# A change to a kernel

A Trainium2 kernel in Tile. Each change is traced through the code before it is run; then its result is given, and at the end why.

## The inputs

From the reference program:

~~~python
D_MODEL = 2048
BATCH = 1
SEQ = 256
DEPTH = 1
MEM_LEN = 256
N_BRANCH = 4
MIX_WIDTH = D_MODEL // 4
NSA_HEAD_DIM = 64
NSA_HEADS = MIX_WIDTH // NSA_HEAD_DIM
NSA_KV_GROUPS = 2
NSA_GQA = NSA_HEADS // NSA_KV_GROUPS
NSA_N_BRANCH = 3
NSA_CMP_LEN = 32
NSA_CMP_STRIDE = 16
NSA_SEL_BLOCK = 64
NSA_N_SEL = 16
NSA_WINDOW = 512
NSA_Q_BLOCK = 128
NSA_FORCE_SCORE = 1e6
HGRN_HEAD_DIM = 128
HGRN_HEADS = MIX_WIDTH // HGRN_HEAD_DIM
HGRN_CHUNK = 64
HGRN_F_MIN = 1e-6
POOL_WINDOWS = (2, 4, 8, 16)
POOL_GROUPS = 4
POOL_GROUP_DIM = MIX_WIDTH // POOL_GROUPS
SG_CHUNK = 128
SG_HEADS = 4
SG_HEAD_DIM = MIX_WIDTH // SG_HEADS
X_HEADS = 4
X_HEAD_DIM = 128
X_WIDTH = X_HEADS * X_HEAD_DIM
D_FF = 5632
CONV_WIDTH = 3
LN_EPS = 1e-5
NEG_INF = -1e30
DEEPNORM_ALPHA = (2 * DEPTH) ** 0.25
DEEPNORM_BETA = (8 * DEPTH) ** -0.25
W_IN_COLS = sum(IN_SPLITS)
kernel_name = 'hybrid_nsa_hgrn2_pool_sgu_deepnorm'
~~~

The reference program's inputs, by name, type and shape:

~~~text
x: float32 [1, 256, 2048]
mem: float32 [1, 256, 2048]
w_in: float32 [1, 2048, 13080]
nsa_cmp_pos: float32 [1, 2, 32, 64]
nsa_cmp_w: float32 [1, 2, 32, 64, 64]
hgrn_lb_logits: float32 [1, 512]
hgrn_norm_g: float32 [1, 512]
pool_w: float32 [1, 4, 128, 128]
pool_scale: float32 [1, 512]
sg_ln_g: float32 [1, 512]
sg_ln_b: float32 [1, 512]
sg_w: float32 [1, 4, 128, 128]
sg_b: float32 [1, 4, 128]
w_branch: float32 [1, 4, 512, 2048]
w_mix_out: float32 [1, 2048, 2048]
ln_mix_g: float32 [1, 2048]
ln_mix_b: float32 [1, 2048]
mem_ln_g: float32 [2048]
mem_ln_b: float32 [2048]
xattn_q: float32 [1, 2048, 512]
xattn_k: float32 [1, 2048, 512]
xattn_v: float32 [1, 2048, 512]
xattn_o: float32 [1, 512, 2048]
ln_x_g: float32 [1, 2048]
ln_x_b: float32 [1, 2048]
ffn_in: float32 [1, 2048, 11264]
ffn_conv_w: float32 [1, 3, 5632]
ffn_conv_b: float32 [1, 5632]
ffn_out: float32 [1, 5632, 2048]
ln_ffn_g: float32 [1, 2048]
ln_ffn_b: float32 [1, 2048]
~~~

## The kernel

This version passes the check below.

~~~python
from contextlib import ExitStack
import numpy as np
import concourse.bass as bass
import concourse.tile as tile
from concourse import mybir
from concourse._compat import with_exitstack
F32 = mybir.dt.float32
F32R = mybir.dt.float32r
AF = mybir.ActivationFunctionType
ALU = mybir.AluOpType
AX = mybir.AxisListType
P = 128
T = 256
D = 2048
FF = 5632
EPS = 1e-5
ALPHA = 2.0 ** 0.25
NEG = -1e32
C_ID = 0
C_D0 = 128
C_D1 = 256
C_DC = 512
C_RM = 544
C_EPS = 545
C_MEMG = 546
C_MEMB = 562
C_MIXG = 578
C_MIXB = 594
C_LXG = 610
C_LXB = 626
C_PSC = 642
C_CW = 646
C_CB = 778
C_POS = 822
C_SEL = 886
C_END = 1014
def PLAN(v0):
    t = [3, 5, 7, 9] + [11, 12] + [13, 13, 14, 15, 15, 15] + [16, 16, 17, 17, 17, 17]
    return {v0 + i: v0 + a for i, a in enumerate(t)}
def PLAN2(v0):
    t = [15, 15, 15, 15, 15, 15, 17, 17, 18, 19, 20, 21]
    return {v0 + 6 + i: v0 + a for i, a in enumerate(t)}
FS = 6
WAIT2 = (5, 5)
LEVELS = (64, 32, 16, 8, 4, 2, 1)
CH_F, CH_Q, CH_I, CH_G = "hf", "hq", "hi", "hg"
@with_exitstack
def trunk_kernel(ctx: ExitStack, tc: tile.TileContext, A, out: bass.AP):
    nc = tc.nc
    ctx.enter_context(tc.manual_schedule())
    p_raw = ctx.enter_context(tc.tile_pool(name="raw", bufs=3))
    p_wh = ctx.enter_context(tc.tile_pool(name="wh", bufs=4))
    p_wl = ctx.enter_context(tc.tile_pool(name="wl", bufs=4))
    p_g = ctx.enter_context(tc.tile_pool(name="g", bufs=32))
    p_h = ctx.enter_context(tc.tile_pool(name="h", bufs=8))
    p_c = ctx.enter_context(tc.tile_pool(name="c", bufs=1))
    p_s = ctx.enter_context(tc.tile_pool(name="s", bufs=8))
    p_mm = ctx.enter_context(tc.tile_pool(name="mm", bufs=4, space=bass.MemoryType.PSUM))
    p_sd = ctx.enter_context(tc.tile_pool(name="sd", bufs=4, space=bass.MemoryType.PSUM))
    uid = [0]
    def nm(s):
        uid[0] += 1
        return f"{s}_{uid[0]}"
    def g_tile(shape, dt=F32, s="g"):
        return p_g.tile(shape, dt, tag="g", name=nm(s))
    def h_tile(shape, dt=F32, s="h"):
        return p_h.tile(shape, dt, tag="h", name=nm(s))
    def s_tile(n, s="s"):
        return p_s.tile([P, n], F32, tag=f"s{n}", name=nm(s))
    def mm_ps(s="mm"):
        return p_mm.tile([P, 512], F32, tag="mm", name=nm(s))
    def sd_ps(s="sd"):
        return p_sd.tile([P, 512], F32, tag="sd", name=nm(s))
    def rf(ap):
        return ap.bitcast(F32)
    V, S, G, PE = nc.vector, nc.scalar, nc.gpsimd, nc.tensor
    def split(h_out, l_out, src):
        S.copy(h_out, src)
        V.tensor_sub(l_out, src, rf(h_out))
    units = A["units"]
    st = {"dma": 0, "prep": 0}
    raws = {}
    preps = {}
    xraw = []
    XT = []
    def issue_x(k0, n):
        r = xraw[k0 // 4]
        nc.sync.dma_start(r[:, k0 % 4:k0 % 4 + n, :], A["xT"][:, k0:k0 + n, :])
    def issue_dma():
        u = st["dma"]
        if u >= len(units):
            return
        src, n = units[u]
        if u < 4:
            xraw.append(g_tile([P, 4, T], s="xtraw"))
        r = p_raw.tile([P, 4, n], F32, tag="raw", name=nm("raw"))
        rr = r.rearrange("p a n -> p (a n)")
        if u == 0:
            issue_x(0, 1)
            for q in range(4):
                nc.sync.dma_start(rr[:, q * n:(q + 1) * n], src[:, q * n:(q + 1) * n])
                if q < 3:
                    issue_x(q + 1, 1)
        else:
            if u < 4:
                issue_x(4 * u, 4)
            nc.sync.dma_start(rr, src)
        raws[u] = r
        st["dma"] += 1
    deep = 290
    spill = {i for i in range(8, deep) if i % 3 == 2}
    plan, plan2 = {}, {}
    def prep_one():
        i = st["prep"]
        u, hh = divmod(i, 2)
        if u >= len(units):
            return
        while st["dma"] <= u:
            issue_dma()
        n = units[u][1]
        r = raws[u]
        if i in spill:
            wh, wl = g_tile([P, 2, n], F32R, s="wh"), g_tile([P, 2, n], F32R, s="wl")
        else:
            wh = p_wh.tile([P, 2, n], F32R, tag="wh", name=nm("wh"))
            wl = p_wl.tile([P, 2, n], F32R, tag="wl", name=nm("wl"))
        if i < 8:
            x2 = g_tile([P, 2, 2, T], F32R, s="xT")
            XT.append(x2)
            step_ = 1 if i < 2 else 2
            for q in range(0, 2, step_):
                split(x2[:, q:q + step_, 0, :], x2[:, q:q + step_, 1, :], xraw[u][:, 2 * hh + q:2 * hh + q + step_, :])
                split(wh[:, q:q + step_, :], wl[:, q:q + step_, :], r[:, 2 * hh + q:2 * hh + q + step_, :])
        else:
            split(wh, wl, r[:, 2 * hh:2 * hh + 2, :])
        preps[i] = (wh, wl)
        st["prep"] += 1
        if hh == 1:
            del raws[u]
            issue_dma()
    cur = [0]
    def next_half(ahead=None):
        i = cur[0]
        cur[0] += 1
        if ahead is None:
            ahead = 4 if 8 <= i < deep - 4 else 2
        prep_to(plan.get(i, i + ahead))
        return preps.pop(i)
    def prep_to(i):
        while st["prep"] <= min(i, 2 * len(units) - 1):
            prep_one()
    active = []
    def step():
        for gen in list(active):
            try:
                next(gen)
            except StopIteration:
                active.remove(gen)
    def drain():
        while active:
            step()
    def tm_half(ps, X, hb, nk, w, t):
        wh, wl = w
        n = wh.shape[2]
        for j in range(2):
            first = hb == 0 and j == 0
            last = hb == nk // 2 - 1 and j == 1
            xh = X[hb][:, j, 0, t * P:(t + 1) * P]
            xl = X[hb][:, j, 1, t * P:(t + 1) * P]
            PE.matmul(ps[:, :n], xh, wh[:, j, :], start=first, stop=False)
            PE.matmul(ps[:, :n], xh, wl[:, j, :], start=False, stop=False)
            PE.matmul(ps[:, :n], xl, wh[:, j, :], start=False, stop=last)
    def skewed(parts, evac, keep=None):
        base = cur[0]
        ws = []
        for t in range(2):
            ps = keep[t] if keep else None
            for k, (X, hb, nk, ev) in enumerate(parts):
                if t == 0:
                    ws.append(next_half())
                if ps is None:
                    ps = mm_ps()
                tm_half(ps, X, hb, nk, ws[k], t)
                if ev is not None:
                    evac(ps, ev, t)
                    ps = None
                if t == 1:
                    prep_to(plan2.get(base + k, base + len(parts) + k))
                step()
    def chunk_tm(X, nk, evac):
        ps = [mm_ps(), mm_ps()]
        for hb in range(nk // 2):
            w = next_half()
            for t in range(2):
                tm_half(ps[t], X, hb, nk, w, t)
            if hb == nk // 2 - 1:
                evac(ps)
            step()
    def chunk_fm(X, nk, evac, alloc=None):
        ps = [(alloc or mm_ps)() for _ in range(4)]
        for hb in range(nk // 2):
            wh, wl = next_half()
            for c in range(4):
                for j in range(2):
                    first = hb == 0 and j == 0
                    last = hb == nk // 2 - 1 and j == 1
                    x2 = X[hb][:, j, :, :].rearrange("p a t -> p (a t)")
                    if first:
                        PE.matmul(ps[c], wh[:, j, c * P:(c + 1) * P], x2, start=True, stop=False)
                    PE.matmul(ps[c][:, :T], wl[:, j, c * P:(c + 1) * P], X[hb][:, j, 0, :], start=False, stop=False)
                    if not first:
                        PE.matmul(ps[c], wh[:, j, c * P:(c + 1) * P], x2, start=False, stop=last)
            if hb == nk // 2 - 1:
                evac(ps)
            step()
    def fm_sum(dst, ps, scale=1.0, shape=None):
        tmp = h_tile([P, T], s="fmt")
        S.activation(tmp, ps[:, T:], AF.Copy, scale=scale)
        src, t2 = ps[:, :T], tmp[:, :]
        if shape is not None:
            src, t2 = shape(src), shape(t2)
        V.scalar_tensor_tensor(dst, src, scale, t2, op0=ALU.mult, op1=ALU.add)
    cst = p_c.tile([P, C_END], F32, tag="cst", name="cst")
    ident = cst[:, C_ID:C_ID + P]
    eps = cst[:, C_EPS:C_EPS + 1]
    def consts():
        while st["dma"] < 4:
            yield
        nc.sync.dma_start(cst, A["cst"])
    def load(name, shape, s, pool=g_tile):
        t_ = pool(shape, s=s)
        G.dma_start(t_, A[name])
        return t_
    def load_row(name, n, s, pool=h_tile):
        t_ = pool([P, n], s=s)
        G.dma_start(t_, A[name].partition_broadcast(P))
        return t_
    BR = {}
    def br_alloc(n):
        BR[n] = [g_tile([P, 2, 2, T], F32R, s=f"br{n}") for _ in range(2)]
    done = set()
    hg = {}
    def hg_f(ps):
        fs = g_tile([P, 2, 512], s="hgf")
        for t in range(2):
            S.activation(fs[:, t, :], ps[t], AF.Sigmoid)
        hg["f"] = fs
    def hg_q(ps):
        hg["qk"] = [g_tile([P, 4, 2, P], s="qk") for _ in range(2)]
        for h in range(4):
            tmp = h_tile([P, T], s="fmt")
            S.copy(tmp, ps[h][:, T:])
            for t in range(2):
                V.tensor_add(hg["qk"][t][:, h, 1, :], ps[h][:, t * P:(t + 1) * P], tmp[:, t * P:(t + 1) * P])
        hg["q_ok"] = True
    def hg_i(ps):
        iv = g_tile([P, 2, 512], s="hgi")
        for t in range(2):
            S.copy(iv[:, t, :], ps[t])
        hg["i"] = iv
    def hg_g(ps):
        sg = g_tile([P, 2, 512], s="hgs")
        ng = load_row("norm_g", 512, "ng")
        for t in range(2):
            S.activation(sg[:, t, :], ps[t], AF.Silu)
            V.tensor_mul(sg[:, t, :], sg[:, t, :], ng)
        hg["sg"] = sg
    def hgrn():
        while st["dma"] < 5:
            yield
        lg = h_tile([P, 512], s="lg")
        nc.sync.dma_start(lg, A["lb_logits"].partition_broadcast(P))
        lbt = h_tile([P, 512], s="lb")
        oml = h_tile([P, 512], s="oml")
        hgm_raw = g_tile([P, 1024], s="hgmr")
        nc.sync.dma_start(hgm_raw, A["hgM"][:, 0:1024])
        hgm_raw2 = h_tile([P, 512], s="hgmr2")
        nc.sync.dma_start(hgm_raw2, A["hgM"][:, 640:1152])
        yield
        V.tensor_sub(lbt, lg, lg)
        S.activation(lbt, lbt, AF.Exp)
        yield
        V.reciprocal(oml, lbt)
        yield
        V.tensor_mul(lbt, lbt, oml)
        V.tensor_sub(lbt, lbt, lbt)
        V.tensor_scalar(oml, lbt, -1.0, 1.0, op0=ALU.mult, op1=ALU.add)
        hgm = g_tile([P, 1024], F32R, s="hgm")
        G.tensor_copy(hgm, hgm_raw)
        hgm2 = h_tile([P, 512], F32R, s="hgm2")
        G.tensor_copy(hgm2, hgm_raw2)
        hmask = load("hgmask", [P, 8, P], "hmask")
        yield
        while "f" not in hg:
            yield
        fs = hg["f"]
        lf = g_tile([P, 2, 512], s="lf")
        for t in range(2):
            f = fs[:, t, :]
            V.tensor_mul(f, f, oml)
            V.tensor_add(f, f, lbt)
            V.tensor_scalar(f, f, 1e-6, None, op0=ALU.max)
            S.activation(lf[:, t, :], f, AF.Ln)
            V.tensor_scalar(f, f, -1.0, 1.0, op0=ALU.mult, op1=ALU.add)
            yield
        lh = g_tile([P, 2, 512], F32R, s="lh")
        ll = g_tile([P, 2, 512], F32R, s="ll")
        for t in range(2):
            split(lh[:, t, :], ll[:, t, :], lf[:, t, :])
            yield
        while "q_ok" not in hg:
            yield
        qk = hg["qk"]
        for t in range(2):
            pt = sd_ps()
            for h in range(4):
                PE.transpose(pt[:, h * P:(h + 1) * P], fs[:, t, h * P:(h + 1) * P], ident)
            S.copy(qk[t][:, :, 0, :], pt.rearrange("p (h t) -> p h t", h=4))
            yield
        at = {}
        xs = {}
        def stage_a(h, t):
            x = g_tile([P, 8, P], s="X")
            for q in range(2):
                pe = sd_ps()
                for k, w in enumerate((lh, ll)):
                    c0 = t * P + q * 512
                    lhsT = w[:, t, h * P:(h + 1) * P]
                    rhs = hgm[:, c0:c0 + 512] if c0 + 512 <= 1024 else hgm2
                    PE.matmul(pe, lhsT, rhs, start=k == 0, stop=k == 1)
                S.activation(x[:, 4 * q:4 * q + 4, :], pe.rearrange("p (l t) -> p l t", l=4), AF.Exp)
            b = qk[t][:, h, :, :]
            ci, l0 = (0, 1) if t == 0 else (7, 0)
            V.tensor_mul(x[:, ci, :], x[:, ci, :], b[:, t, :])
            for n, m in enumerate(LEVELS):
                v = bass.AP(tensor=b.tensor, offset=b.offset, ap=[list(b.ap[0]), [2 * m, P // (2 * m)], [P + m, 2], [1, m]])
                xv = x[:, l0 + n, :].rearrange("p (b two m) -> p b two m", two=2, m=m)
                V.tensor_tensor(xv, xv, v, op=ALU.mult)
            xs[h, t] = (x, ci, l0)
        def stage_b(h, t):
            x, ci, l0 = xs[h, t]
            pm = g_tile([P, 8, P], s="Pm")
            for q in range(2):
                pp = sd_ps()
                for r in range(4):
                    n = 4 * q + r
                    o = pp[:, r * P:(r + 1) * P]
                    if n < 7:
                        PE.matmul(o, x[:, l0 + n, :], x[:, l0 + n, :], start=True, stop=True)
                    else:
                        PE.matmul(o, qk[t][:, h, 0, :], qk[t][:, h, 1, :], start=True, stop=True)
                V.tensor_mul(pm[:, 4 * q:4 * q + 4, :], pp.rearrange("p (l t) -> p l t", l=4), hmask[:, 4 * q:4 * q + 4, :])
            a = h_tile([P, 3, P], s="At") if t == 0 else at[h]
            at[h] = a
            V.tensor_reduce(out=a[:, t, :], in_=pm.rearrange("p l t -> p t l"), axis=AX.X, op=ALU.add)
            if t == 1:
                x0, c0, _ = xs[h, 0]
                pc = sd_ps()
                PE.matmul(pc[:, :P], x0[:, c0, :], x[:, ci, :], start=True, stop=True)
                S.copy(a[:, 2, :], pc[:, :P])
                del xs[h, 0], xs[h, 1]
        ot = [None, None]
        while "i" not in hg or "sg" not in hg:
            yield
        iv, sg = hg["i"], hg["sg"]
        on = g_tile([P, 2, 512], s="hgo")
        hss = s_tile(8, "hss")
        def stage_c(h):
            a = at[h]
            po = sd_ps()
            hs = slice(h * P, (h + 1) * P)
            PE.matmul(po[:, :P], a[:, 0, :], iv[:, 0, hs], start=True, stop=True)
            PE.matmul(po[:, P:2 * P], a[:, 2, :], iv[:, 0, hs], start=True, stop=False)
            PE.matmul(po[:, P:2 * P], a[:, 1, :], iv[:, 1, hs], start=False, stop=True)
            S.copy(on[:, :, hs], po[:, :2 * P].rearrange("p (t c) -> p t c", t=2))
            sq = h_tile([P, 2, P], s="sq")
            for t in range(2):
                S.activation(sq[:, t, :], on[:, t, hs], AF.Square, accum_out=hss[:, 2 * h + t:2 * h + t + 1])
        its = [(h, t) for h in range(4) for t in range(2)]
        for n, (h, t) in enumerate(its):
            stage_a(h, t)
            yield
            stage_b(h, t)
            if n >= 3 and t == 1:
                stage_c(h - 1)
        yield
        yield
        stage_c(3)
        yield
        br_alloc(1)
        hr = s_tile(8, "hr")
        V.tensor_scalar(hr, hss, 1.0 / P, EPS, op0=ALU.mult, op1=ALU.add)
        S.activation(hr, hr, AF.Sqrt)
        V.reciprocal(hr, hr)
        for t in range(2):
            for h in range(4):
                hs = slice(h * P, (h + 1) * P)
                V.scalar_tensor_tensor(on[:, t, hs], on[:, t, hs], hr[:, 2 * h + t:2 * h + t + 1], sg[:, t, hs], op0=ALU.mult, op1=ALU.mult)
        yield
        for t in range(2):
            pt = sd_ps()
            for h in range(4):
                PE.transpose(pt[:, h * P:(h + 1) * P], on[:, t, h * P:(h + 1) * P], ident)
            for q in range(2):
                o = BR[1][q]
                split(o[:, :, 0, t * P:(t + 1) * P], o[:, :, 1, t * P:(t + 1) * P],
                      pt[:, q * 256:(q + 1) * 256].rearrange("p (j t) -> p j t", j=2))
            yield
        done.add(1)
    ns = {}
    def ns_kv(ps):
        kc = h_tile([P, T], s="kc")
        vc = h_tile([P, T], s="vc")
        fm_sum(kc, ps[0])
        fm_sum(vc, ps[1])
        kb = ns["kb"]
        for b in range(2):
            tmp = h_tile([P, T], s="fmt")
            S.copy(tmp, ps[2 + b][:, T:])
            for g in range(2):
                r = slice(64 * g, 64 * g + 64)
                V.tensor_add(kb[r, b, g, :], ps[2 + b][r, :T], tmp[r, :])
        ns["kc"], ns["vc"] = kc, vc
    def ns_q(ps):
        qt = g_tile([P, 4, T], s="nq")
        for j in range(4):
            fm_sum(qt[:, j, :], ps[j], scale=0.125)
        ns["q"] = qt
    def ns_v(ps):
        vp = ns["vp"]
        gs = s_tile(48, "gs")
        for t in range(2):
            pv = ps[t][:, :T].rearrange("p (b g e) -> p b g e", b=2, g=2)
            for g in range(2):
                S.copy(vp[:, t, :, g, 64 * g:64 * g + 64], pv[:, :, g, :])
            S.activation(gs[:, 24 * t:24 * t + 24], ps[t][:, T:T + 24], AF.Sigmoid)
        gv = gs[:, 0:24].rearrange("p (j n g) -> p j n g", j=4, n=3)[:, :, 0, :]
        V.tensor_scalar(gv, gv, cst[:, C_RM:C_RM + 1], None, op0=ALU.mult)
        ns["gs"] = gs
    def nsa_pre():
        ns["kb"] = g_tile([P, 2, 2, T], s="kb")
        G.memset(ns["kb"], 0.0)
        yield
        ns["vp"] = g_tile([P, 2, 2, 2, P], s="vp")
        G.memset(ns["vp"], 0.0)
        ns["kcb"] = p_c.tile([P, 2, 16], F32, tag="kcb", name="kcb")
        G.memset(ns["kcb"], 0.0)
        yield
    def nsa():
        while "kc" not in ns:
            yield
        wts = []
        for i in range(2):
            w = g_tile([P, 8, P], s="wc")
            G.dma_start(w, A["wcmp"][i])
            wts.append(w)
        tbs = []
        for kv, nme in enumerate(("kc", "vc")):
            src = ns[nme]
            tb = h_tile([P, 32, 16], s="tb")
            V.memset(tb[:, :, 15:16], 0.0)
            ov = bass.AP(tensor=src.tensor, offset=src.offset, ap=[list(src.ap[0]), [1, 32], [16, 15]])
            pos = cst[:, C_POS + 32 * kv:C_POS + 32 * kv + 32]
            V.tensor_tensor(tb[:, :, 0:15], ov, pos.unsqueeze(2).to_broadcast([P, 32, 15]), op=ALU.add)
            tbs.append(tb)
        yield
        vcm = load("vcmask", [P, 4, P], "vcm", pool=h_tile)
        css = []
        for kv in range(2):
            pc = sd_ps()
            for i in range(4):
                u = 4 * kv + i
                w = wts[u]
                for l in range(8):
                    tv = tbs[kv][:, 8 * i + l, :]
                    first, last = i == 0 and l == 0, i == 3 and l == 7
                    PE.matmul(pc[:16, :P], tv, w[:, l, :], start=first, stop=last)
                if u + 2 < 8:
                    w = g_tile([P, 8, P], s="wc")
                    G.dma_start(w, A["wcmp"][u + 2])
                    wts.append(w)
                yield
            cs = h_tile([16, P], s="cs")
            S.copy(cs, pc[:16, :P])
            css.append(cs)
        kcs, vcs = css
        yield
        pr_ = sd_ps()
        PE.matmul(pr_[:, :P], cst[:16, C_SEL:C_SEL + P], vcs, start=True, stop=True)
        vcb = h_tile([P, 4, P], s="vcb")
        V.tensor_tensor(vcb, pr_[:, :P].unsqueeze(1).to_broadcast([P, 4, P]), vcm, op=ALU.mult)
        pk = sd_ps()
        PE.transpose(pk[:, :16], kcs, ident[:16, :16])
        kcb = ns["kcb"]
        for g in range(2):
            r = slice(64 * g, 64 * g + 64)
            S.copy(kcb[r, g, 0:15], pk[r, 0:15])
        while "q" not in ns or "gs" not in ns:
            yield
        qt, kb, vp, gs = ns["q"], ns["kb"], ns["vp"], ns["gs"]
        br_alloc(0)
        kbv = kb.rearrange("p b g s -> p (b g) s")
        yield
        pcts = []
        for t in range(2):
            pc = sd_ps()
            for j in range(4):
                PE.matmul(pc[:, 32 * j:32 * j + 32], qt[:, j, t * P:(t + 1) * P], kcb.rearrange("p g c -> p (g c)"), start=True, stop=True)
            sc = h_tile([P, 8, 16], s="sc")
            dc = cst[:, C_DC + 16 * t:C_DC + 16 * t + 16]
            for j in range(4):
                for g in range(2):
                    n = 2 * j + g
                    V.scalar_tensor_tensor(sc[:, n, :], dc, 2.0 ** -(4 * g + j + 1), pc[:, 16 * n:16 * n + 16], op0=ALU.mult, op1=ALU.add)
            mx = s_tile(8, "mx")
            V.tensor_reduce(out=mx, in_=sc, axis=AX.X, op=ALU.max)
            V.tensor_sub(sc, sc, mx.unsqueeze(2).to_broadcast([P, 8, 16]))
            S.activation(sc, sc, AF.Exp)
            sm = s_tile(8, "sm")
            V.tensor_reduce(out=sm, in_=sc[:, :, 0:15], axis=AX.X, op=ALU.add)
            V.reciprocal(sm, sm)
            gv = gs[:, 24 * t:24 * t + 24].rearrange("p (j n g) -> p j n g", j=4, n=3)[:, :, 0, :]
            V.tensor_mul(sm.rearrange("p (j g) -> p j g", j=4), sm.rearrange("p (j g) -> p j g", j=4), gv)
            V.tensor_mul(sc, sc, sm.unsqueeze(2).to_broadcast([P, 8, 16]))
            yield
            pt = sd_ps()
            PE.transpose(pt[:, :P], sc.rearrange("p n c -> p (n c)"), ident)
            pct = h_tile([P, P], s="pct")
            S.copy(pct, pt[:, :P])
            pcts.append(pct)
        pr = {}
        def stage_s(j, t):
            n = P * (t + 1)
            dd = cst[:, C_D0:C_D0 + P] if t == 0 else cst[:, C_D1:C_D1 + T]
            sp = g_tile([P, 4, n], s="S")
            mx = s_tile(4, "mx")
            sm = s_tile(4, "sm4")
            lhsT = qt[:, j, t * P:(t + 1) * P]
            for b in range(2 - (t == 0)):
                ps = sd_ps()
                if t == 0:
                    PE.matmul(ps, lhsT, kbv[:, :, 0:P], start=True, stop=True)
                    for g in range(2):
                        V.scalar_tensor_tensor(sp[:, g::2, :], dd.unsqueeze(1).to_broadcast([P, 2, P]), 2.0 ** -(4 * g + j + 1),
                                               ps.rearrange("p (b g s) -> p b g s", b=2, g=2)[:, :, g, :], op0=ALU.mult, op1=ALU.add)
                else:
                    PE.matmul(ps, lhsT, kb[:, b, :, :].rearrange("p g s -> p (g s)"), start=True, stop=True)
                    for g in range(2):
                        V.scalar_tensor_tensor(sp[:, 2 * b + g, :], dd, 2.0 ** -(4 * g + j + 1), ps[:, g * T:(g + 1) * T], op0=ALU.mult, op1=ALU.add)
            V.tensor_reduce(out=mx, in_=sp, axis=AX.X, op=ALU.max, negate=True)
            for n_ in range(4):
                S.activation(sp[:, n_, :], sp[:, n_, :], AF.Exp, bias=mx[:, n_:n_ + 1], accum_out=sm[:, n_:n_ + 1])
            V.reciprocal(sm, sm)
            c0 = 24 * t + 6 * j + 2
            V.tensor_mul(sm, sm, gs[:, c0:c0 + 4])
            for n_ in range(4):
                V.tensor_scalar(sp[:, n_, :], sp[:, n_, :], sm[:, n_:n_ + 1], None, op0=ALU.mult)
            pr[j, t] = sp
        pts = {}
        def stage_t(j, t):
            sp = pr.pop((j, t))
            pt_s = g_tile([P, t + 1, 4, P], s="PT")
            for k in range(t + 1):
                pt = sd_ps()
                for n_ in range(4):
                    PE.transpose(pt[:, n_ * P:(n_ + 1) * P], sp[:, n_, k * P:(k + 1) * P], ident)
                if k == 0:
                    S.copy(pt_s[:, k, :, :], pt.rearrange("p (n t) -> p n t", n=4))
                else:
                    V.tensor_copy(pt_s[:, k, :, :], pt.rearrange("p (n t) -> p n t", n=4))
            pts[j, t] = pt_s
        def stage_o(j, t):
            pt_s = pts.pop((j, t))
            po = sd_ps()
            k_ = 0
            tot = 4 * (t + 1) + 1
            for k in range(t + 1):
                for n_ in range(4):
                    b, g = divmod(n_, 2)
                    PE.matmul(po[:, :P], vp[:, k, b, g, :], pt_s[:, k, n_, :], start=k_ == 0, stop=False)
                    k_ += 1
            PE.matmul(po[:, :P], vcb[:, j, :], pcts[t], start=False, stop=True)
            o = BR[0][j // 2]
            split(o[:, j % 2, 0, t * P:(t + 1) * P], o[:, j % 2, 1, t * P:(t + 1) * P], po[:, :P])
        its = [(j, t) for t in range(2) for j in range(4)]
        for n in range(len(its) + 3):
            if n >= 3:
                stage_o(*its[n - 3])
            if 2 <= n < len(its) + 2:
                stage_t(*its[n - 2])
            yield
            if n < len(its):
                stage_s(*its[n])
            yield
        done.add(0)
    pl = {}
    def pl_c(ps):
        c = g_tile([P, 2, 512], s="plc")
        for t in range(2):
            S.copy(c[:, t, :], ps[t])
        pl["c"] = c
    def pool_mix():
        bands = []
        for i in range(2):
            b = g_tile([P, 2, 384], s="band")
            G.dma_start(b, A["band"][:, 2 * i:2 * i + 2, :])
            bands.append(b)
        pw = load("pool_w", [P, 4, P], "pw", pool=h_tile)
        while "c" not in pl or 0 not in done:
            yield
        c = pl["c"]
        br_alloc(2)
        yield
        for g in range(4):
            b = bands[g // 2][:, g % 2, :]
            pp = sd_ps()
            gs_ = slice(g * P, (g + 1) * P)
            PE.matmul(pp[:, :T], c[:, 0, gs_], b[:, 0:T], start=True, stop=False)
            PE.matmul(pp[:, P:T], c[:, 1, gs_], b[:, T:T + P], start=False, stop=True)
            pt = h_tile([P, T], s="plp")
            S.copy(pt, pp[:, :T])
            yield
            py = sd_ps()
            PE.matmul(py[:, :T], pw[:, g, :], pt, start=True, stop=True)
            y = h_tile([P, T], s="ply")
            V.tensor_scalar(y, py[:, :T], cst[:, C_PSC + g:C_PSC + g + 1], None, op0=ALU.mult)
            o = BR[2][g // 2]
            split(o[:, g % 2, 0, :], o[:, g % 2, 1, :], y)
            yield
        done.add(2)
    sgs = {}
    def sg_v(ps):
        v = g_tile([P, 2, 512], s="sgv")
        for t in range(2):
            S.activation(v[:, t, :], ps[t], AF.Gelu_apprx_tanh)
        sgs["v"] = v
    def sg_u(ps):
        u = g_tile([P, 4, T], s="sgu")
        for c in range(4):
            fm_sum(u[:, c, :], ps[c])
        S.activation(u, u, AF.Gelu_apprx_tanh)
        sgs["u"] = u
    def sgu():
        while "v" not in sgs or 0 not in done:
            yield
        lng = load_row("sg_ln_g", 512, "slg")
        lnb = load_row("sg_ln_b", 512, "slb")
        wm = load("sg_wT", [P, 4, P], "wm", pool=h_tile)
        G.affine_select(out=wm, in_=wm, pattern=[[0, 4], [1, P]], compare_op=ALU.is_ge, fill=0.0, base=0, channel_multiplier=-1)
        v = sgs["v"]
        yield
        for t in range(2):
            stt = s_tile(6, "st6")
            V.bn_stats(stt, v[:, t, :])
            mv = s_tile(2, "mv")
            V.bn_aggr(mv, stt)
            rs = s_tile(1, "rs")
            S.activation(rs, mv[:, 1:2], AF.Sqrt, bias=eps)
            V.reciprocal(rs, rs)
            V.tensor_scalar(v[:, t, :], v[:, t, :], mv[:, 0:1], rs, op0=ALU.subtract, op1=ALU.mult)
            V.tensor_mul(v[:, t, :], v[:, t, :], lng)
            V.tensor_add(v[:, t, :], v[:, t, :], lnb)
            yield
        sb = h_tile([P, 4, P], s="sb")
        G.dma_start(sb, A["sg_b"].partition_broadcast(P))
        while "u" not in sgs:
            yield
        u = sgs["u"]
        br_alloc(3)
        yield
        for t in range(2):
            pv = sd_ps()
            for g in range(4):
                PE.matmul(pv[:, g * P:(g + 1) * P], v[:, t, g * P:(g + 1) * P], wm[:, g, :], start=True, stop=True)
            tmp = h_tile([P, 4, P], s="vst")
            V.tensor_add(tmp, pv.rearrange("p (g q) -> p g q", g=4), sb)
            V.tensor_mul(tmp, tmp, u[:, :, t * P:(t + 1) * P])
            for q in range(2):
                o = BR[3][q]
                split(o[:, :, 0, t * P:(t + 1) * P], o[:, :, 1, t * P:(t + 1) * P], tmp[:, 2 * q:2 * q + 2, :])
            yield
        done.add(3)
    active.append(consts())
    active.append(hgrn())
    chunk_tm(XT, 16, hg_f)
    chunk_fm(XT, 16, hg_q)
    chunk_tm(XT, 16, hg_i)
    active.append(nsa_pre())
    chunk_tm(XT, 16, hg_g)
    chunk_fm(XT, 16, ns_kv)
    active.append(nsa())
    chunk_tm(XT, 16, ns_v)
    chunk_fm(XT, 16, ns_q)
    chunk_tm(XT, 16, sg_v)
    active.append(sgu())
    chunk_fm(XT, 16, sg_u)
    active.append(pool_mix())
    chunk_tm(XT, 16, pl_c)
    MT = []
    def to_fm(tm, dst):
        for t in range(2):
            pt = sd_ps()
            for k in range(4):
                PE.transpose(pt[:, k * P:(k + 1) * P], tm[:, t, k * P:(k + 1) * P], ident)
            for q in range(2):
                o = dst[q]
                split(o[:, :, 0, t * P:(t + 1) * P], o[:, :, 1, t * P:(t + 1) * P],
                      pt[:, q * 256:(q + 1) * 256].rearrange("p (j t) -> p j t", j=2))
            yield
    def merge(dc, m, k, n):
        sig = g_tile([P, 2, 512], s="sig")
        def ev_gate(ps):
            for t in range(2):
                S.activation(sig[:, t, :], ps[t], AF.Sigmoid)
        def ev_y(ps):
            for t in range(2):
                if k == 0:
                    V.tensor_mul(m[:, t, :], ps[t], sig[:, t, :])
                else:
                    V.tensor_mul(sig[:, t, :], ps[t], sig[:, t, :])
                    V.tensor_add(m[:, t, :], m[:, t, :], sig[:, t, :])
        chunk_tm(XT, 16, ev_gate)
        while n not in done:
            step()
        chunk_tm(BR[n], 4, ev_y)
    for dc in range(4):
        m = g_tile([P, 2, 512], s="m")
        for k, n in enumerate((1, 0, 2, 3)):
            merge(dc, m, k, n)
        dst = [g_tile([P, 2, 2, T], F32R, s="mT") for _ in range(2)]
        MT += dst
        active.append(to_fm(m, dst))
    drain()
    def ln_stats(stt, t):
        mv = s_tile(2, "mv")
        V.bn_aggr(mv, stt[:, t, :, :].rearrange("p a b -> p (a b)"))
        rs = s_tile(1, "rs")
        S.activation(rs, mv[:, 1:2], AF.Sqrt, bias=eps)
        V.reciprocal(rs, rs)
        nmr = s_tile(1, "nmr")
        V.tensor_scalar(nmr, mv[:, 0:1], rs, -1.0, op0=ALU.mult, op1=ALU.mult)
        return rs, nmr, mv
    def fm_ln(z, stt, cg, cb, dst):
        for t in range(2):
            rs, nmr, _ = ln_stats(stt, t)
            S.activation(z[0][:, t, :], z[0][:, t, :], AF.Identity, bias=nmr, scale=rs)
            yield
            for n in range(4):
                if n < 3:
                    S.activation(z[n + 1][:, t, :], z[n + 1][:, t, :], AF.Identity, bias=nmr, scale=rs)
                pt = sd_ps()
                for k in range(4):
                    PE.transpose(pt[:, k * P:(k + 1) * P], z[n][:, t, k * P:(k + 1) * P], ident)
                yield
                affine_split(pt, n, t, cg, cb, dst)
                yield
    def tm_ln(z, stt, t, cg, cb, dst, wait):
        rs, nmr, _ = ln_stats(stt, t)
        def norm(n):
            zz = z[n][:, t, :]
            S.activation(zz, zz, AF.Identity, bias=nmr, scale=rs)
        norm(0)
        for _ in range(wait):
            yield
        for n in range(4):
            if n < 3:
                norm(n + 1)
            pt = sd_ps()
            for k in range(4):
                PE.transpose(pt[:, k * P:(k + 1) * P], z[n][:, t, k * P:(k + 1) * P], ident)
            affine_split(pt, n, t, cg, cb, dst)
            yield
    def affine_split(pt, n, t, cg, cb, dst):
        full = h_tile([P, 4, P], s="lnf")
        for k in range(4):
            c = 4 * n + k
            S.activation(full[:, k, :], pt[:, k * P:(k + 1) * P], AF.Identity, bias=cst[:, cb + c:cb + c + 1], scale=cst[:, cg + c:cg + c + 1])
        for q in range(2):
            o = dst[2 * n + q]
            split(o[:, :, 0, t * P:(t + 1) * P], o[:, :, 1, t * P:(t + 1) * P], full[:, 2 * q:2 * q + 2, :])
    def tm_affine(z, i):
        gg, bb = load_gain(i)
        yield
        for t in range(2):
            for n in range(4):
                h, r = divmod(n, 2)
                zz = z[n][:, t, :]
                G.tensor_mul(zz, zz, gg[h][:, 512 * r:512 * r + 512])
                G.tensor_add(zz, zz, bb[h][:, 512 * r:512 * r + 512])
                yield
    def load_gain(i):
        res = []
        for k in range(2):
            row = []
            for h in range(2):
                t_ = g_tile([P, 1024], s="gain")
                G.dma_start(t_, A["lnv"][2 * i + k, 1024 * h:1024 * h + 1024].partition_broadcast(P))
                row.append(t_)
            res.append(row)
        return res
    def new_x(k, s):
        return [g_tile([P, 2, 2, T], F32R, s=s) for _ in range(k)]
    MEMT = []
    def mem_gen():
        mt = []
        stt = s_tile(48, "stt")
        stv = stt.rearrange("p (t n s) -> p t n s", t=2, n=4)
        for n in range(4):
            t_ = g_tile([P, 2, 512], s="mem")
            G.dma_start(t_, A["memr"][n])
            mt.append(t_)
        yield
        yield
        for n in range(4):
            for t in range(2):
                V.bn_stats(stv[:, t, n, :], mt[n][:, t, :])
            yield
        MEMT.extend(new_x(8, "memT"))
        yield from fm_ln(mt, stv, C_MEMG, C_MEMB, MEMT)
    def residual(z, stv, done_t):
        def ev(ps, n, t):
            V.scalar_tensor_tensor(z[n][:, t, :], z[n][:, t, :], ALPHA, ps, op0=ALU.mult, op1=ALU.add)
            V.bn_stats(stv[:, t, n, :], z[n][:, t, :])
            if n == 3:
                done_t(t)
        return ev
    def residual_chunks(X, nk, z, stv, done_t, skew=4):
        ev = residual(z, stv, done_t)
        nh = nk // 2
        todo = [(n, hb) for n in range(4) for hb in range(nh)]
        ps = None
        for n, hb in todo[:-skew]:
            if hb == 0:
                ps = [mm_ps(), mm_ps()]
            w = next_half()
            for t in range(2):
                tm_half(ps[t], X, hb, nk, w, t)
            if hb == nh - 1:
                for t in range(2):
                    ev(ps[t], n, t)
                ps = None
            step()
        skewed([(X, hb, nk, n if hb == nh - 1 else None) for n, hb in todo[-skew:]], ev, ps)
    def new_stats():
        stt = s_tile(48, "stt")
        return stt.rearrange("p (t n s) -> p t n s", t=2, n=4)
    z = []
    for n in range(4):
        t_ = g_tile([P, 2, 512], s="xr")
        G.dma_start(t_, A["xr"][n])
        z.append(t_)
    active.append(mem_gen())
    stv = new_stats()
    X1 = []
    def ln1(t):
        if t == 0:
            X1.extend(new_x(8, "x1T"))
        active.append(tm_ln(z, stv, t, C_MIXG, C_MIXB, X1, (5, 5)[t]))
    residual_chunks(MT, 16, z, stv, ln1)
    kt = g_tile([P, 4, T], s="kT")
    qx = g_tile([P, 4, T], s="qxT")
    def ev_to(dst):
        def ev(ps):
            for h in range(4):
                fm_sum(dst[:, h, :], ps[h])
        return ev
    def v_half(lo, hi):
        for hb in range(lo, hi):
            w = next_half()
            for t in range(2):
                tm_half(psv[t], MEMT, hb, 16, w, t)
            if hb == 7:
                vx = g_tile([P, 2, 512], s="vx")
                for t in range(2):
                    S.copy(vx[:, t, :], psv[t])
                va["v"] = vx
            step()
    chunk_fm(MEMT, 16, ev_to(kt))
    psv = [sd_ps(), sd_ps()]
    v_half(0, 4)
    drain()
    active.append(tm_affine(z, 0))
    chunk_fm(X1, 16, ev_to(qx))
    va = {}
    OX = new_x(2, "oxT")
    xscale = 128.0 ** -0.5
    def xattn():
        pps = []
        for t in range(2):
            pr = g_tile([P, 4, T], s="xP")
            mx = s_tile(4, "mx")
            sm = s_tile(4, "sm4")
            for q in range(2):
                sp = sd_ps()
                for r in range(2):
                    h = 2 * q + r
                    PE.matmul(sp[:, r * T:(r + 1) * T], qx[:, h, t * P:(t + 1) * P], kt[:, h, :], start=True, stop=True)
                V.tensor_reduce(out=mx[:, 2 * q:2 * q + 2], in_=sp.rearrange("p (r m) -> p r m", r=2), axis=AX.X, op=ALU.max)
                V.tensor_scalar(mx[:, 2 * q:2 * q + 2], mx[:, 2 * q:2 * q + 2], -xscale, None, op0=ALU.mult)
                for r in range(2):
                    h = 2 * q + r
                    S.activation(pr[:, h, :], sp[:, r * T:(r + 1) * T], AF.Exp, bias=mx[:, h:h + 1], scale=xscale, accum_out=sm[:, h:h + 1])
            V.reciprocal(sm, sm)
            for h in range(4):
                V.tensor_scalar(pr[:, h, :], pr[:, h, :], sm[:, h:h + 1], None, op0=ALU.mult)
            pps.append(pr)
            yield
        pvs = []
        for t in range(2):
            pr = pps[t]
            pt_s = g_tile([P, 2, 4, P], s="xPT")
            for k in range(2):
                pt = sd_ps()
                for h in range(4):
                    PE.transpose(pt[:, h * P:(h + 1) * P], pr[:, h, k * P:(k + 1) * P], ident)
                S.copy(pt_s[:, k, :, :], pt.rearrange("p (h t) -> p h t", h=4))
            pvs.append(pt_s)
            yield
        while "v" not in va:
            yield
        vx = va["v"]
        for t in range(2):
            po = sd_ps()
            for h in range(4):
                for k in range(2):
                    PE.matmul(po[:, h * P:(h + 1) * P], vx[:, k, h * P:(h + 1) * P], pvs[t][:, k, h, :], start=k == 0, stop=k == 1)
            for q in range(2):
                o = OX[q]
                split(o[:, :, 0, t * P:(t + 1) * P], o[:, :, 1, t * P:(t + 1) * P],
                      po[:, q * 256:(q + 1) * 256].rearrange("p (j t) -> p j t", j=2))
            yield
    v0 = cur[0]
    o0, f0 = v0 + 4, v0 + 12
    spill.update([o0 + 1, o0 + 3, o0 + 5, o0 + 6, o0 + 7, f0, f0 + 1])
    plan.update(PLAN(v0))
    plan2.update(PLAN2(v0))
    active.append(xattn())
    v_half(4, 8)
    stv2 = new_stats()
    drain()
    X2 = []
    def ln2(t):
        if t == 0:
            X2.extend(new_x(8, "x2T"))
        active.append(tm_ln(z, stv2, t, C_LXG, C_LXB, X2, WAIT2[t]))
    residual_chunks(OX, 4, z, stv2, ln2, skew=6)
    UT = {}
    def ffn_gate(ps, c, gall):
        for k in range(4):
            f = 4 * c + k
            gt = h_tile([P, T + 2], s="gt")
            G.memset(gt[:, 0:2], 0.0)
            fm_sum(gt[:, 2:], ps[k])
            yield
            ac = h_tile([P, T], s="ac")
            cw = C_CW + 3 * f
            V.tensor_scalar(ac, gt[:, 0:T], cst[:, cw:cw + 1], cst[:, C_CB + f:C_CB + f + 1], op0=ALU.mult, op1=ALU.add)
            V.scalar_tensor_tensor(ac, gt[:, 1:T + 1], cst[:, cw + 1:cw + 2], ac, op0=ALU.mult, op1=ALU.add)
            V.scalar_tensor_tensor(ac, gt[:, 2:T + 2], cst[:, cw + 2:cw + 3], ac, op0=ALU.mult, op1=ALU.add)
            S.activation(gall[:, k, :], ac, AF.Silu)
            yield
    def ffn_up(ps, c, gall):
        for k in range(4):
            f = 4 * c + k
            u = h_tile([P, T], s="uf")
            fm_sum(u, ps[k])
            yield
            V.tensor_mul(u, u, gall[:, k, :])
            o = ut(f)
            split(o[:, f % 2, 0, :], o[:, f % 2, 1, :], u)
            yield
    def ut(f):
        if f // 2 not in UT:
            UT[f // 2] = g_tile([P, 2, 2, T], F32R, s="uT")
        return UT[f // 2]
    def ffn(c):
        gall = g_tile([P, 4, T], s="gall")
        chunk_fm(X2, 16, lambda ps: active.append(ffn_gate(ps, c, gall)))
        chunk_fm(X2, 16, lambda ps: active.append(ffn_up(ps, c, gall)), alloc=sd_ps)
    def up_first(up, gall):
        ps = [mm_ps(), mm_ps()]
        skewed([(X2, hb, 16, None) for hb in range(FS)], None, ps)
        for hb in range(FS, 8):
            w = next_half()
            for t in range(2):
                tm_half(ps[t], X2, hb, 16, w, t)
                if hb == 7:
                    S.copy(up[:, t, :], ps[t])
            step()
        def rest():
            yield
            for k in range(4):
                pt = mm_ps()
                for t in range(2):
                    PE.transpose(pt[:, t * P:(t + 1) * P], up[:, t, k * P:(k + 1) * P], ident)
                S.copy(upT[:, k, :], pt[:, :T])
                yield
            while not fin:
                yield
            for k in range(4):
                V.tensor_mul(upT[:, k, :], upT[:, k, :], gall[:, k, :])
                o = ut(k)
                split(o[:, k % 2, 0, :], o[:, k % 2, 1, :], upT[:, k, :])
                yield
        fin = []
        upT = g_tile([P, 4, T], s="upT")
        active.append(rest())
        def gate0(ps):
            def go():
                yield from ffn_gate(ps, 0, gall)
                fin.append(1)
            active.append(go())
        chunk_fm(X2, 16, gate0, alloc=sd_ps)
    up_first(g_tile([P, 2, 512], s="up0"), g_tile([P, 4, T], s="gall"))
    def save():
        yield from tm_affine(z, 1)
        for n in range(4):
            nc.sync.dma_start(A["x2"][n], z[n])
    active.append(save())
    for c in range(1, 11):
        ffn(c)
    z = []
    for n in range(4):
        t_ = g_tile([P, 2, 512], s="xr2")
        G.dma_start(t_, A["x2"][n])
        z.append(t_)
    gain3 = load_gain(2)
    stv3 = new_stats()
    def ln3(t):
        def go():
            rs, nmr, mv = ln_stats(stv3, t)
            for n in range(4):
                h, r = divmod(n, 2)
                zz = z[n][:, t, :]
                gg, bb = (gain3[k][h][:, 512 * r:512 * r + 512] for k in range(2))
                if n == 0:
                    V.scalar_tensor_tensor(zz, zz, mv[:, 0:1], gg, op0=ALU.subtract, op1=ALU.mult)
                    V.scalar_tensor_tensor(zz, zz, rs, bb, op0=ALU.mult, op1=ALU.add)
                else:
                    S.activation(zz, zz, AF.Identity, bias=nmr, scale=rs)
                    e = G if n == 2 else V
                    e.tensor_mul(zz, zz, gg)
                    e.tensor_add(zz, zz, bb)
                nc.sync.dma_start(out[t * P:(t + 1) * P, n * 512:(n + 1) * 512], zz)
                if t == 0:
                    yield
        active.append(go())
    residual_chunks(UT, 44, z, stv3, ln3)
    drain()
def _shape_constants():
    p = np.arange(P)
    s = np.arange(T)
    c = np.zeros((P, C_MEMG), np.float32)
    c[:, C_ID:C_ID + P] = np.eye(P)
    d0 = p[:, None] - s[None, :P]
    c[:, C_D0:C_D0 + P] = np.where(d0 >= 0, -d0, NEG)
    d1 = P + p[:, None] - s[None, :]
    c[:, C_D1:C_D1 + T] = np.where(d1 >= 0, -d1, NEG)
    for t in range(2):
        dc = P * t + p[:, None] - (16 * np.arange(15)[None, :] + 31)
        c[:, C_DC + 16 * t:C_DC + 16 * t + 15] = np.where(dc >= 0, -dc, NEG)
        c[:, C_DC + 16 * t + 15] = NEG
    c[:, C_RM] = p >= 31
    c[:, C_EPS] = EPS
    hm = np.zeros((P, 9, P), np.float32)
    u, t = p[:, None], p[None, :]
    hm[:, 0] = u > t
    hm[:, 8] = u <= t
    mask = np.zeros((P, 8, P), np.float32)
    for n, m in enumerate(LEVELS):
        mid = t // (2 * m) * (2 * m) + m
        right = t >= mid
        hm[:, 1 + n] = np.where(right, (u >= mid) & (u <= t), (u > t) & (u < mid))
        mask[:, n] = (u // (2 * m) == t // (2 * m)) & (u % (2 * m) < m) & (t % (2 * m) >= m)
    mask[:, 7] = u == t
    band = np.zeros((P, 4, 384), np.float32)
    full = np.arange(T)
    for g, w in enumerate((2, 4, 8, 16)):
        src, dst = full[:, None], full[None, :]
        cnt = np.minimum(dst + 1, w).astype(np.float32)
        b = np.where((src <= dst) & (src > dst - w), np.float32(1.0) / cnt, 0.0).astype(np.float32)
        b = b - (src == dst)
        band[:, g, :T] = b[:P, :]
        band[:, g, T:] = b[P:, P:]
    vm = np.zeros((P, 4, P), np.float32)
    for j in range(4):
        for g in range(2):
            r = j * 32 + g * 16
            vm[r:r + 15, j, g * 64:g * 64 + 64] = 1.0
    return c, hm.reshape(P, 1152), mask, band, vm
def _units(w, cols):
    k = w.shape[0]
    return np.ascontiguousarray(w[:, cols].reshape(k // 512, 4, P, -1).transpose(0, 2, 1, 3))
def _layout(i):
    L = {}
    w_in = i["w_in"][0]
    qcols = np.arange(512).reshape(2, 4, 64).transpose(1, 0, 2).reshape(-1)
    kv = 512 + np.arange(768).reshape(6, 128)
    gcols = 1280 + np.arange(24).reshape(2, 4, 3).transpose(1, 2, 0).reshape(-1)
    b0, c0, d0, m0 = 1304, 3352, 3864, 4888
    def blk(o):
        return np.arange(o, o + 512)
    seq = []
    for cols in (blk(b0 + 512), blk(b0), blk(b0 + 1024), blk(b0 + 1536), np.concatenate([kv[0], kv[1], kv[2], kv[4]])):
        seq.append(_units(w_in, cols))
    L["wv"] = _units(w_in, np.concatenate([kv[3], kv[5], gcols])).reshape(4, P, -1)
    for cols in (qcols, blk(d0 + 512), blk(d0), blk(c0)):
        seq.append(_units(w_in, cols))
    wb = i["w_branch"][0]
    arows = np.arange(512).reshape(2, 4, 64).transpose(1, 0, 2).reshape(-1)
    for dc in range(4):
        for n in (1, 0, 2, 3):
            seq.append(_units(w_in, blk(m0 + n * D + dc * 512)))
            w = wb[n][arows] if n == 0 else wb[n]
            seq.append(_units(w, blk(dc * 512)))
    for n in range(4):
        seq.append(_units(i["w_mix_out"][0], blk(n * 512)))
    seq.append(_units(i["xattn_k"][0], blk(0)))
    wv = _units(i["xattn_v"][0], blk(0))
    seq += [wv[:2], _units(i["xattn_q"][0], blk(0)), wv[2:]]
    for n in range(4):
        seq.append(_units(i["xattn_o"][0], blk(n * 512)))
    fi = i["ffn_in"][0]
    for c in range(11):
        pair = [_units(fi, blk(c * 512)), _units(fi, blk(FF + c * 512))]
        seq += pair if c else pair[::-1]
    for n in range(4):
        seq.append(_units(i["ffn_out"][0], blk(n * 512)))
    L["wa"] = np.concatenate(seq, 0).reshape(-1, P, 2048)
    L["xT"] = np.ascontiguousarray(i["x"][0].T.reshape(16, P, T).transpose(1, 0, 2))
    L["xr"] = np.ascontiguousarray(i["x"][0].reshape(2, P, 4, 512).transpose(2, 1, 0, 3))
    L["memr"] = np.ascontiguousarray(i["mem"][0].reshape(2, P, 4, 512).transpose(2, 1, 0, 3))
    cst, hm, mask, band, vm = _shape_constants()
    sel = np.zeros((P, P), np.float32)
    sel[:16] = np.tile(np.eye(16, dtype=np.float32), 8)
    def pv(a):
        return a.reshape(-1, P).T
    cw = i["ffn_conv_w"][0].reshape(3, 44, P).transpose(2, 1, 0).reshape(P, 132)
    pos = i["nsa_cmp_pos"][0]
    pos = np.concatenate([pos, pos], 2).transpose(2, 0, 1).reshape(P, 64)
    L["cst"] = np.ascontiguousarray(np.concatenate([
        cst, pv(i["mem_ln_g"]), pv(i["mem_ln_b"]), pv(i["ln_mix_g"][0]), pv(i["ln_mix_b"][0]), pv(i["ln_x_g"][0]), pv(i["ln_x_b"][0]),
        pv(i["pool_scale"][0]), cw, pv(i["ffn_conv_b"][0]), pos, sel], 1))
    L["hgM"], L["hgmask"], L["band"], L["vcmask"] = hm, mask, band, vm
    wc = i["nsa_cmp_w"][0]
    wblk = np.zeros((2, 32, 2, 64, 2, 64), np.float32)
    wblk[:, :, 0, :, 0, :] = wc
    wblk[:, :, 1, :, 1, :] = wc
    L["wcmp"] = np.ascontiguousarray(wblk.reshape(2, 4, 8, P, P).transpose(0, 1, 3, 2, 4).reshape(8, P, 8, P))
    L["lb_logits"] = i["hgrn_lb_logits"][0]
    L["norm_g"] = i["hgrn_norm_g"][0]
    L["pool_w"] = np.ascontiguousarray(i["pool_w"][0].transpose(1, 0, 2))
    L["sg_ln_g"] = i["sg_ln_g"][0]
    L["sg_ln_b"] = i["sg_ln_b"][0]
    L["sg_wT"] = np.ascontiguousarray(i["sg_w"][0].transpose(2, 0, 1))
    L["sg_b"] = i["sg_b"][0]
    L["lnv"] = np.stack([i["ln_mix_g"][0], i["ln_mix_b"][0], i["ln_x_g"][0], i["ln_x_b"][0], i["ln_ffn_g"][0], i["ln_ffn_b"][0]])
    return {k: np.ascontiguousarray(v) for k, v in L.items()}
def _unit_list(A):
    u = [(A["wa"][k], 512) for k in range(A["wa"].shape[0])]
    return u[:20] + [(A["wv"][k], 280) for k in range(4)] + u[20:]
def kernel(**inputs):
    import concourse.bacc as _bacc
    import concourse.tile as _tile
    from concourse.bass_utils import run_bass_kernel_spmd as _run
    nc = _bacc.Bacc("TRN2", target_bir_lowering=False, num_devices=1)
    lay = _layout({k: np.asarray(v) for k, v in inputs.items()})
    arrays, A = {}, {}
    for name, a in lay.items():
        arrays[f"in_{name}"] = a
        A[name] = nc.dram_tensor(f"in_{name}", a.shape, mybir.dt.from_np(a.dtype), kind="ExternalInput").ap()
    A["units"] = _unit_list(A)
    A["x2"] = nc.dram_tensor("x2_scratch", (4, P, 2, 512), F32, kind="Internal").ap()
    out = nc.dram_tensor("out_0", (T, D), F32, kind="ExternalOutput").ap()
    with _tile.TileContext(nc) as tc:
        trunk_kernel(tc, A, out)
    r = _run(nc, [arrays], core_ids=[0])
    return r.results[0]["out_0"].reshape(1, T, D)
~~~

## The check

Each version is built for the chip and then run in the instruction-level simulator with its race detector on. The run must end, and the outputs must be finite and agree with the reference within bounds. A version can fail by a data race, a semaphore race, a deadlock, NaN or inf, wrong values, a read of memory that it has not written, or a refusal by the build. The simulator fills memory that was never written with NaN and refuses most reads of bytes that still belong to an earlier tile. Tile gives a tile its slot at its first write; tiles of one tag take their slots in the order in which the code first writes them, while other ready work may be reordered; a deadlock over slots is found when the kernel is built.

## Change 1, to the kernel above

~~~diff
--- before.py
+++ after.py
@@ -277,6 +277,8 @@
         hgm_raw2 = h_tile([P, 512], s="hgmr2")
         nc.sync.dma_start(hgm_raw2, A["hgM"][:, 640:1152])
         yield
+        while "q_ok" not in hg:
+            yield
         V.tensor_sub(lbt, lg, lg)
         S.activation(lbt, lbt, AF.Exp)
         yield
@@ -291,8 +293,6 @@
         G.tensor_copy(hgm2, hgm_raw2)
         hmask = load("hgmask", [P, 8, P], "hmask")
         yield
-        while "f" not in hg:
-            yield
         fs = hg["f"]
         lf = g_tile([P, 2, 512], s="lf")
         for t in range(2):
@@ -307,8 +307,6 @@
         ll = g_tile([P, 2, 512], F32R, s="ll")
         for t in range(2):
             split(lh[:, t, :], ll[:, t, :], lf[:, t, :])
-            yield
-        while "q_ok" not in hg:
             yield
         qk = hg["qk"]
         for t in range(2):
@@ -697,39 +695,34 @@
     active.append(pool_mix())
     chunk_tm(XT, 16, pl_c)
     MT = []
-    def to_fm(tm, dst):
-        for t in range(2):
-            pt = sd_ps()
-            for k in range(4):
-                PE.transpose(pt[:, k * P:(k + 1) * P], tm[:, t, k * P:(k + 1) * P], ident)
-            for q in range(2):
-                o = dst[q]
-                split(o[:, :, 0, t * P:(t + 1) * P], o[:, :, 1, t * P:(t + 1) * P],
-                      pt[:, q * 256:(q + 1) * 256].rearrange("p (j t) -> p j t", j=2))
-            yield
-    def merge(dc, m, k, n):
-        sig = g_tile([P, 2, 512], s="sig")
+    def merge(m, k, n):
+        sig = g_tile([P, 4, T], s="sig")
         def ev_gate(ps):
-            for t in range(2):
-                S.activation(sig[:, t, :], ps[t], AF.Sigmoid)
+            for c in range(4):
+                fm_sum(sig[:, c, :], ps[c])
+            S.activation(sig, sig, AF.Sigmoid)
         def ev_y(ps):
-            for t in range(2):
+            if k == 3:
+                dst = [g_tile([P, 2, 2, T], F32R, s="mT") for _ in range(2)]
+                MT.extend(dst)
+            for c in range(4):
+                y = h_tile([P, T], s="y")
+                fm_sum(y, ps[c])
                 if k == 0:
-                    V.tensor_mul(m[:, t, :], ps[t], sig[:, t, :])
+                    V.tensor_mul(m[:, c, :], y, sig[:, c, :])
                 else:
-                    V.tensor_mul(sig[:, t, :], ps[t], sig[:, t, :])
-                    V.tensor_add(m[:, t, :], m[:, t, :], sig[:, t, :])
-        chunk_tm(XT, 16, ev_gate)
-        while n not in done:
-            step()
-        chunk_tm(BR[n], 4, ev_y)
+                    V.tensor_mul(y, y, sig[:, c, :])
+                    V.tensor_add(m[:, c, :], m[:, c, :], y)
+                if k == 3:
+                    o = dst[c // 2]
+                    split(o[:, c % 2, 0, :], o[:, c % 2, 1, :], m[:, c, :])
+        chunk_fm(XT, 16, ev_gate)
+        drain()
+        chunk_fm(BR[n], 4, ev_y, alloc=sd_ps)
     for dc in range(4):
-        m = g_tile([P, 2, 512], s="m")
+        m = g_tile([P, 4, T], s="m")
         for k, n in enumerate((1, 0, 2, 3)):
-            merge(dc, m, k, n)
-        dst = [g_tile([P, 2, 2, T], F32R, s="mT") for _ in range(2)]
-        MT += dst
-        active.append(to_fm(m, dst))
+            merge(m, k, n)
     drain()
     def ln_stats(stt, t):
         mv = s_tile(2, "mv")
~~~

### Trace

1. The diff, hunk by hunk.
- Hunk 1 puts `while "q_ok" not in hg: yield` in `hgrn` before `V.tensor_sub(lbt, lg, lg)`. It touches when lbt, oml, hgm, hgm2 and hmask (tags "g" and "h") are first written.
- Hunk 2 drops the wait on `"f"` before `fs = hg["f"]`.
- Hunk 3 drops the second `q_ok` wait and keeps one `yield` in the lh/ll loop.
- Hunk 4 removes `to_fm`. `merge` becomes feature-major: sig and m are [P,4,T], both products use `chunk_fm`, the branch product allocates from `sd_ps`, `drain()` replaces the stepping on `done`, and MT is filled inside `ev_y`.

2. Hunks 1 to 3, names. Is `hg["f"]` set when it is read? `hg_f` runs in the first `chunk_tm`, and `hg_q` ends the following `chunk_fm` with `hg["q_ok"] = True`. So q_ok implies both "f" and "qk". `fs` is written by the Sigmoid, changed in place, and transposed later, in the same order as before. These names close.

3. Hunk 1, timing. q_ok appears before the last step of the hg_q chunk; call that step 0.
- Step 0: sub and exp; step 1: reciprocal; step 2: lbt, oml, hgm, hmask; steps 3 and 4: lf; steps 5 and 6: lh, ll; steps 7 and 8: transposes.
- `while "i" not in hg or "sg" not in hg` is released only at step 16, the end of `hg_g`. The generator is waiting there well before, so `stage_a` starts at the same step as with the early start.

The arithmetic is unchanged: lbt goes 0, 1, 1, 0 and oml ends at 1.

4. Hunk 1, slots. Tag "h" has 8. During `hg_q`, only lg and hgm_raw2 are already written, and the fmt temporaries come one after another. lbt and oml have been named by `tile()` but take no slot before their first write. Later lbt, oml, hgm2 and ng stay under 8. In tag "g", hgm_raw lives longer by one slot, but hgm, hmask, lf, lh and ll all arrive later than before. lf is last read at step 6, before hgi is written at step 8. No new peak appears.

5. Hunk 4, `chunk_fm(XT, 16, ev_gate)`. Four mm tiles of [P,512] fp32 are 2 KiB each, one bank apiece, from `bufs=4`. pl_c's two banks are freed by its copies, issued earlier in the code. Each next gate needs the four banks that `ev_gate` has read, and those reads are already issued. The half counter `cur` advances by 8, as in `chunk_tm`, so units and weights stay aligned.

6. The branch product, `chunk_fm(BR[n], 4, ev_y, alloc=sd_ps)`. It takes all four sd banks. Could a generator ask for an sd bank in the chunk's `step()` while the product holds all four? `drain()` runs just before and empties `active`; nothing is appended inside `merge`, so those steps are empty. The next gate uses mm, and the next product's sd tiles wait only on `ev_y` reads issued earlier. This closes.

7. Does `drain()` end, and does it overfill a pool? Steps are counted from `active.append(nsa())`: ns_v 1 to 8, ns_q 9 to 16, sg_v 17 to 24, sg_u 25 to 32, pl_c 33 to 40. nsa passes its q wait at 16, uses 17 and 18 for compressed scores and 19 to 40 for the 11 trips of two yields, and finishes at 41. sgu then runs 41 to 47; pool_mix runs 41 to 50. The first gate holds steps 41 to 48, so the drain finishes only pool_mix's tail. Every condition (`"c" in pl`, 0 in done, "u" in sgs) is already set, and hgrn finished earlier. BR[1], BR[0], BR[2] and BR[3] all exist and are written before their products.

8. Slots in "h" at `ev_gate`. sgu has issued its last step by then, and pool_mix holds pw and a few temporaries. One fmt at a time fits. In `ev_y`, y and fmt live one pair per c, last used within that trip, so 8 slots suffice.

9. Slots in "g", with 32. At the first drain: XT 8, BR 8, sig 1, c, bands 2, about two spilled halves of two tiles each: roughly 24. At the dc=3 gate: XT 8, BR 8, MT 6, m, sig, spills 4: 28. When `ev_y` with k=3 writes the last two mT tiles, XT has seen its last gate. Old code held m until `to_fm` later, so this is no larger. No cyclic slot wait is found.

10. First trip of the branch product: hb=0, j=0 issues `PE.matmul(ps[c], wh..., start=True)` over all 512 columns, then `wl` into [:T]. Middle trips add wl and then wh. Last trip, hb=1, j=1, ends with `stop=last`, with 2 = nk//2 halves consumed as before. The Trainium skill's PSUM page says a first matmul clears the bits of its whole bank; each c has its own bank, so no other group is cleared. Columns [:T] hold wh·xh + wl·xh and [T:] hold wh·xl: the three terms of `tm_half`.

11. Evacuation operands. `fm_sum` copies ps[:, T:] by ScalarE to SBUF, then VectorE takes ps[:, :T] and the SBUF copy, one PSUM input. The Trainium skill's PSUM page allows one PSUM tensor input for VectorE and says a second reads as zeros; here there is one. Same-bank ScalarE and VectorE accesses are ordered by Tile's dependencies through tmp and the bank.

12. Values and layout. sig[:, c, :] is summed for all four c before Sigmoid over the whole tile. For k=0 every m[:, c, :] is written; k=1 to 3 add y·sig. At k=3, c is split into dst[c//2], half c%2, columns 0 to T. The old transposes put columns q·256 + j·128 in dst[q][:, j], the same feature 128·c + p. MT reaches 8 tiles in dc order, read by `residual_chunks(MT, 16, ...)` as [P,2,2,T]. All halves and both hi/lo planes are written before that read.

13. Removed names: `to_fm` has no other caller, and the outer `drain()` now finds an empty list. `ev_y` creates dst only at k=3 and uses it only there.

14. Weighing. The riskiest new access is the product's use of all four sd banks; `drain()` directly before it closes that. The feature-major write of MT matches its reader, and the hgrn delay is absorbed by the later wait on sg. No fault was found, so the forecast is a pass, with slot pressure in tag "g" the remaining doubt.

Verdict before the run: it passes the check (chance of passing: 90 in 100).

### Result

The version passed the check.

## Why change 1 passed

A near version deadlocked:

~~~text
DeadlockException: Deadlock detected!
Tile raw_561_3052 (needed by I-3053, InstDMACopy from kernel.py::107) is waiting for a slot of tag 'raw' of pool 'raw' (bufs=3); all of that tag's slots are held by raw_521_2873, raw_538_2943, raw_556_3010.
Tile sd_534_2933 (needed by I-2934, InstMatmult from kernel.py::622) is waiting for a slot of tag 'sd' of pool 'sd' (bufs=4); all of that tag's slots are held by sd_528_2909, sd_529_2910, sd_530_2911, sd_531_2912.
If the tiles on a line above must be live at the same time, raise bufs= for their tag or give some of them another tag.
  line 1169, in kernel: with _tile.TileContext(nc) as tc:
~~~

From that version to this one:

~~~diff
--- before.py
+++ after.py
@@ -718,6 +718,5 @@
                     split(o[:, c % 2, 0, :], o[:, c % 2, 1, :], m[:, c, :])
         chunk_fm(XT, 16, ev_gate)
-        while n not in done:
-            step()
+        drain()
         chunk_fm(BR[n], 4, ev_y, alloc=sd_ps)
     for dc in range(4):
~~~

The most fragile place is `chunk_fm(BR[n], 4, ev_y, alloc=sd_ps)`. It takes all four slots of tag 'sd' and frees them only through `ev_y`, after its second half, while `chunk_fm` calls `step()` after each half. `drain()` directly above it empties `active`, so these steps issue nothing.

The near version had `while n not in done: step()` there. For the first product n is 1, already in `done`, so the loop does not step. Counted from `active.append(nsa())`, the first gate ends at step 48. `pool_mix` still has `py = sd_ps()` of g=3 to issue at step 49, the step after the product's first half.

The message fits: sd_534, needed by an InstMatmult, waits while sd_528 to sd_531 hold all four slots. The message places that matmul at kernel.py::622, which by the line numbers of the diffs is `PE.matmul(py[:, :T], pw[:, g, :], pt, start=True, stop=True)`, so sd_534 is `py`. The four consecutive numbers just before it are the product's banks, which `chunk_fm` takes together at its start. The product's second half stands behind that matmul in code order, so its banks are never evacuated. The raw_561 wait likely follows from the stalled work.

The deciding rule comes from the message and the kernel: four slots, all held, and under `tc.manual_schedule()` each engine issues its instructions in the order in which the kernel wrote them.

On a chip. No chip run of this version is shown, and a pass in the simulator leaves that open.

The trace in hindsight. The forecast was right. Step 6 decided it: it asked whether a generator could request an sd bank while the product holds all four, and closed that on `drain()` with nothing appended inside `merge`. Step 7 supplied the count that makes this line necessary: `pool_mix` runs 41 to 50, the first gate 41 to 48, so a tail remains; recounted, it holds.



The run settles the doubt left in step 14 about slots of tag "g", and the slot estimates of steps 4, 8 and 9, which were partial sums rather than full live sets.

To carry over. When a chunk is moved to a PSUM tag that interleaved generators also use, and it takes every slot of that tag, check that no generator that still uses that tag is active at any `step()` between its first matmul and its evacuation. A wait for one named branch does not show that the others have finished.
